# A change to a kernel

A Trainium2 kernel in Tile for eight cores. Each change is traced through the code before it is run; then its result is given, and at the end why.

## The inputs

From the reference program:

~~~python
D_MODEL = 2048
BATCH = 1
SEQ = 256
DEPTH = 2
N_MIXERS = 2
EPS = 1e-6
CHUNK = 128
GMLP_WIDTH = D_MODEL
GMLP_GROUP = 128
GMLP_GROUPS = GMLP_WIDTH // GMLP_GROUP
HEAD_DIM = 128
HEADS_PER_GROUP = D_MODEL // 256
DILATION_CONFIGS = ((128, 1), (512, 4), (2048, 16))
N_DIL = len(DILATION_CONFIGS)
ATTN_WIDTH = HEADS_PER_GROUP * HEAD_DIM
QKV_WIDTH = 3 * N_DIL * ATTN_WIDTH
ROT_DIM = HEAD_DIM // 4
ROPE_THETA = 500000.0
FFN_DIM = 5632
CONV_WIDTH = 3
kernel_name = "hybrid_gmlp_dilated_attn_convffn"
_drawn_inputs = setup_float32
def setup_float32(seed: int = 0) -> dict:
    key = jax.random.key(0)
    ks = jax.random.split(key, 24)
    n_a = (DEPTH + 1) // 2
    n_b = DEPTH // 2
    f32 = jnp.float32
    def dense(k, shape, fan_in):
        return jax.random.normal(k, shape, f32) * (fan_in ** -0.5)
    def gain(k, shape):
        return 1.0 + 0.02 * jax.random.normal(k, shape, f32)
    return {
        "x": jax.random.normal(ks[0], (BATCH, SEQ, D_MODEL), f32),
        "a_ln": gain(ks[1], (n_a, D_MODEL)),
        "a_w_in": dense(ks[2], (n_a, D_MODEL, 2 * GMLP_WIDTH), D_MODEL),
        "a_sgu_ln_g": gain(ks[3], (n_a, GMLP_WIDTH)),
        "a_sgu_ln_b": 0.02 * jax.random.normal(ks[4], (n_a, GMLP_WIDTH), f32),
        "a_w_s": dense(ks[5], (n_a, GMLP_GROUPS, CHUNK, CHUNK), CHUNK),
        "a_b_s": gain(ks[6], (n_a, GMLP_GROUPS, CHUNK)),
        "a_w_out": dense(ks[7], (n_a, GMLP_WIDTH, D_MODEL), GMLP_WIDTH),
        "b_ln": gain(ks[8], (n_b, D_MODEL)),
        "b_w_qkv": dense(ks[9], (n_b, D_MODEL, QKV_WIDTH), D_MODEL),
        "b_w_o": dense(ks[10], (n_b, ATTN_WIDTH, D_MODEL), ATTN_WIDTH),
        "ffn_ln": gain(ks[11], (DEPTH, D_MODEL)),
        "ffn_w_gate": dense(ks[12], (DEPTH, D_MODEL, FFN_DIM), D_MODEL),
        "ffn_w_up": dense(ks[13], (DEPTH, D_MODEL, FFN_DIM), D_MODEL),
        "ffn_conv_w": dense(ks[14], (DEPTH, CONV_WIDTH, FFN_DIM), CONV_WIDTH),
        "ffn_conv_b": 0.02 * jax.random.normal(ks[15], (DEPTH, FFN_DIM), f32),
        "ffn_w_down": dense(ks[16], (DEPTH, FFN_DIM, D_MODEL), FFN_DIM),
        "final_ln": gain(ks[17], (D_MODEL,)),
    }
def setup_float32(seed=0):
    import zlib
    import numpy as np
    out = dict(_drawn_inputs(seed))
    spreads = {}
    factors = {'a_ln': 3.035,
     'a_sgu_ln_g': 7.091,
     'a_sgu_ln_b': 6.998,
     'a_b_s': 4.583,
     'b_ln': 8.0,
     'ffn_ln': 3.277,
     'ffn_conv_b': 4.669,
     'final_ln': 2.82}
    for name, (base, spread) in spreads.items():
        noise = np.random.default_rng([zlib.crc32(name.encode()), seed]).standard_normal(out[name].shape)
        drawn = base * np.exp(spread * noise) if base else spread * noise
        out[name] = __import__('jax').numpy.asarray(drawn.astype(out[name].dtype))
    for name, factor in factors.items():
        out[name] = (out[name] * factor).astype(out[name].dtype)
    return out
def setup_inputs():
    return {k: jnp.asarray(v).astype(jnp.bfloat16) for k, v in setup_float32(0).items()}
~~~

## The kernel

This version passes the check below.

~~~python
import heapq
import numpy as np
import ml_dtypes
import concourse.bass as bass
from concourse import mybir
BF = mybir.dt.bfloat16
FH = mybir.dt.float16
F32 = mybir.dt.float32
ALU = mybir.AluOpType
ACT = mybir.ActivationFunctionType
AX = mybir.AxisListType
G8 = [list(range(8))]
ALL = ("core_a", "core_b", "hbm")
NEG = -1.0e30
def input_shard_spec():
    return {
        "a_sgu_ln_g": (None, ALL),
        "a_sgu_ln_b": (None, ALL),
        "a_w_s": (None, ALL, None, None),
        "a_b_s": (None, ALL, None),
        "a_w_out": (None, None, ALL),
        "b_ln": (None, ALL),
        "b_w_o": (None, None, ALL),
        "ffn_ln": (None, ALL),
        "ffn_w_gate": (None, None, ALL),
        "ffn_w_up": (None, None, ALL),
        "ffn_conv_w": (None, None, ALL),
        "ffn_conv_b": (None, ALL),
        "ffn_w_down": (None, ALL, None),
    }
def _consts():
    q = np.arange(128)[:, None]
    k = np.arange(128)[None, :]
    allow = [
        q >= k,
        (q >= k) & ((q - k) % 4 == 0),
        (q >= k) & ((q - k) % 16 == 0),
        k >= q,
        (q - k) % 4 == 0,
        (q - k) % 16 == 0,
    ]
    masks = np.concatenate([np.where(a, 0.0, NEG) for a in allow], axis=1)
    ident = np.eye(128)
    rot = np.zeros((128, 32))
    for i in range(16):
        rot[i + 16, i] = -1.0
        rot[i, i + 16] = 1.0
    cb = np.concatenate([masks, ident, rot], axis=1).astype(ml_dtypes.bfloat16)
    pos = np.arange(256, dtype=np.float32)
    inv = np.float32(500000.0) ** (-np.arange(0, 32, 2, dtype=np.float32) / np.float32(32))
    ang = (pos[:, None] * inv[None, :]).astype(np.float32)
    cs = np.zeros((32, 512), np.float32)
    cs[:16, :256] = np.cos(ang).T
    cs[16:, :256] = np.cos(ang).T
    cs[:16, 256:] = np.sin(ang).T
    cs[16:, 256:] = np.sin(ang).T
    tril = np.where(k >= q, 1.0, 0.0)
    p = np.arange(128)
    blk = (p[:, None] // 8 == p[None, :] // 8).astype(np.float32)
    cf = np.concatenate([np.eye(128), blk, tril], axis=1).astype(np.float32)
    return cb, cs.astype(np.float16), cf
class Sched:
    def __init__(self):
        self.clk = 0.0
        self.q = []
        self.n = 0
        self.busy = False
    def push(self, t, gen):
        self.n += 1
        heapq.heappush(self.q, (t, self.n, gen))
    def step(self, t, gen):
        self.busy = True
        d = next(gen, None)
        self.busy = False
        if d is not None:
            self.push(t + d, gen)
    def run_due(self):
        while self.q and self.q[0][0] <= self.clk:
            t, _, gen = heapq.heappop(self.q)
            self.step(t, gen)
    def adv(self, dt):
        self.clk += dt
        if not self.busy:
            self.run_due()
    def until(self, t):
        while self.q and self.q[0][0] <= t:
            self.clk = max(self.clk, self.q[0][0])
            t0, _, gen = heapq.heappop(self.q)
            self.step(t0, gen)
        self.clk = max(self.clk, t)
    def need(self, cond):
        while not cond():
            t, _, gen = heapq.heappop(self.q)
            self.clk = max(self.clk, t)
            self.step(t, gen)
    def drain(self):
        while self.q:
            t, _, gen = heapq.heappop(self.q)
            self.clk = max(self.clk, t)
            self.step(t, gen)
def kernel(tc, ins, outs):
    nc = tc.nc
    out = outs[0]
    cb_np, cs_np, cf_np = _consts()
    cb_d = nc.inline_tensor(cb_np, name="cb")
    cs_d = nc.inline_tensor(cs_np, name="cs")
    cf_d = nc.inline_tensor(cf_np, name="cf")
    pid = nc.sync.partition_id()
    from contextlib import ExitStack
    with ExitStack() as es:
        P = es.enter_context(tc.sbuf_pool(name="main", bufs=1))
        T2 = es.enter_context(tc.sbuf_pool(name="t2", bufs=2))
        PS = es.enter_context(tc.psum_pool(name="ps", bufs=6))
        PQ = es.enter_context(tc.psum_pool(name="pq", bufs=2))
        ET = mybir.EngineType
        es.enter_context(tc.manual_schedule(engines={ET.PE, ET.DVE, ET.Activation}))
        S = Sched()
        QD = 3.6
        LAT = [4.2]
        def mm(o, l, r, start, stop, cols, skip=True):
            nc.tensor.matmul(o, l, r, start=start, stop=stop, skip_group_check=skip)
            S.adv(cols * 0.000513)
        def spawn(gen):
            S.push(S.clk, gen)
            if not S.busy:
                S.run_due()
        xt = P.tile([128, 3, 2048], BF, name="xt", tag="wq")
        xo = P.tile([128, 2, 256], BF, name="xo")
        cb = P.tile([128, 928], BF, name="cbt")
        alr = P.tile([16, 128], BF, name="alr")
        cf = P.tile([128, 384], F32, name="cft")
        prm = P.tile([13, 704], BF, name="prm")
        bsB = P.tile([128, 2, 128], BF, name="bsB")
        ws = P.tile([128, 2, 128], BF, name="ws")
        gf = P.tile([128, 256], BF, name="gf")
        cs = P.tile([32, 512], FH, name="cst")
        nc.vector.memset(prm[:], 0.0)
        nc.sync.dma_start(out=xt[:, 0, :], in_=ins["x"][0, 0:128, :])
        nc.scalar.dma_start(out=cb[:, 768:928], in_=cb_d[:, 768:928])
        nc.scalar.dma_start(out=alr[:], in_=ins["a_ln"][0, :].rearrange("(t p) -> t p", p=128))
        nc.scalar.dma_start(out=cf[:], in_=cf_d[:, :])
        ident = cb[:, 768:896]
        idh = P.tile([128, 160], FH, name="idh")
        identh = idh[:, 0:128]
        identf = cf[:, 0:128]
        blk8 = cf[:, 128:256]
        flight = []
        def wload(out_ap, in_ap, depth=3):
            d = nc.sync.dma_start(out=out_ap, in_=in_ap)
            if len(flight) >= depth:
                tc.add_manual_dep(d.ins, flight[-depth].ins.name,
                                  mybir.DependencyInfo(mybir.DependencyClass.Sync, mybir.DependencyReason.DATA),
                                  reason="load pacing")
            flight.append(d)
        wA = P.tile([128, 12288], BF, name="wA", tag="wA")
        win = wA[:, 0:8192].rearrange("p (k n) -> p k n", n=512)
        wout = wA[:, 8192:12288].rearrange("p (k n) -> p k n", n=256)
        nc.gpsimd.dma_start(out=prm[8:9, 0:256], in_=ins["a_sgu_ln_g"][:, :])
        nc.gpsimd.dma_start(out=prm[9:10, 0:256], in_=ins["a_sgu_ln_b"][:, :])
        nc.gpsimd.dma_start(out=prm[11:13, 0:256], in_=ins["ffn_ln"][:, :])
        nc.gpsimd.dma_start(out=prm[10:11, 0:256], in_=ins["b_ln"][:, :])
        def act_params():
            nc.scalar.dma_start(out=ws[:], in_=ins["a_w_s"][0].rearrange("g t s -> t g s"))
            nc.scalar.dma_start(out=bsB[:], in_=ins["a_b_s"][0, :, :].partition_broadcast(128))
            nc.scalar.dma_start(out=prm[0:6, :], in_=ins["ffn_conv_w"][:, :, :].rearrange("l w c -> (l w) c"))
            nc.scalar.dma_start(out=prm[6:8, :], in_=ins["ffn_conv_b"][:, :])
        for part in (1, 0):
            for c in range(4):
                src = ins["a_w_in"][0, c * 512:(c + 1) * 512, bass.ds(pid * 256 + part * 2048, 256)]
                wload(win[:, c * 4:(c + 1) * 4, part * 256:(part + 1) * 256],
                      src.rearrange("(k p) n -> p k n", p=128), depth=4)
            if part == 1:
                nc.sync.dma_start(out=xt[:, 1, :], in_=ins["x"][0, 128:256, :])
                nc.sync.dma_start(out=xo[:], in_=ins["x"][0, :, bass.ds(pid * 256, 256)].rearrange(
                    "(h p) f -> p h f", p=128))
        for c in range(4):
            wload(wout[:, c * 4:(c + 1) * 4, :],
                  ins["a_w_out"][0, c * 512:(c + 1) * 512, :].rearrange("(k p) n -> p k n", p=128))
        def load_gu(l, views, order, depth=3):
            for j, c in order:
                    wv, k0 = views[c]
                    nm = ("ffn_w_gate", "ffn_w_up")[j]
                    wload(wv[:, k0:k0 + 2, j, :],
                          ins[nm][l, c * 256:(c + 1) * 256, :].rearrange("(k p) n -> p k n", p=128), depth=depth)
        def load_d(l, wv):
            for c in (5, 0, 1, 2, 3, 4):
                r0 = c * 128 if c < 5 else 576
                wload(wv[:, c, :], ins["ffn_w_down"][l, r0:r0 + 128, :], depth=2)
        wG = P.tile([128, 16 * 1408], BF, name="wG", tag="wG")
        gu0 = wG[:].rearrange("p (k two n) -> p k two n", two=2, n=704)
        gu0v = [(gu0, 2 * c) for c in range(8)]
        load_gu(0, gu0v, [(j, c) for j in range(2) for c in range(8)])
        wDt = P.tile([128, 6 * 2048], BF, name="wDt", tag="wD")
        wd0 = wDt[:].rearrange("p (k n) -> p k n", n=2048)
        load_d(0, wd0)
        nc.sync.dma_start(out=cb[:, 0:768], in_=cb_d[:, 0:768])
        nc.sync.dma_start(out=cs[:], in_=cs_d[:, :])
        nc.sync.dma_start(
            out=gf[:], in_=ins["final_ln"][:].rearrange("(c f) -> c f", c=8).partition_broadcast(16))
        wq = P.tile([128, 16, 9, 128], BF, name="wq", tag="wq")
        for sec in (3, 4, 5, 0, 1, 2, 6, 7, 8):
            for c in range(2):
                src = ins["b_w_qkv"][0, c * 1024:(c + 1) * 1024, bass.ds(pid * 128 + sec * 1024, 128)]
                wload(wq[:, c * 8:(c + 1) * 8, sec, :], src.rearrange("(k p) n -> p k n", p=128), depth=2)
        wo = P.tile([128, 8, 256], BF, name="wo")
        for c in range(2):
            wload(wo[:, c * 4:(c + 1) * 4, :],
                  ins["b_w_o"][0, c * 512:(c + 1) * 512, :].rearrange("(k p) n -> p k n", p=128))
        wA2 = P.tile([128, 12288], BF, name="wA2", tag="wA")
        gu1a = wA2[:, 0:8 * 1408].rearrange("p (k two n) -> p k two n", two=2, n=704)
        wD2 = P.tile([128, 6 * 2048], BF, name="wD2", tag="wD")
        gu1b = wD2[:, 0:8 * 1408].rearrange("p (k two n) -> p k two n", two=2, n=704)
        gu1v = [(gu1a, 2 * c) for c in range(4)] + [(gu1b, 2 * c) for c in range(4)]
        load_gu(1, gu1v, [(j, c) for c0 in (0, 4) for j in range(2) for c in range(c0, c0 + 4)])
        wG2 = P.tile([128, 16 * 1408], BF, name="wG2", tag="wG")
        wd1 = wG2[:, 0:6 * 2048].rearrange("p (k n) -> p k n", n=2048)
        load_d(1, wd1)
        warm = P.tile([128, 1], F32, name="warm")
        nc.vector.memset(warm[:], 0.0)
        nc.scalar.activation(warm[:], warm[:], ACT.Gelu_apprx_tanh)
        onesf = P.tile([128, 128], F32, name="onesf")
        nc.vector.memset(onesf[:], 1.0)
        onesb128 = P.tile([128, 128], BF, name="onesb128")
        nc.vector.memset(onesb128[:], 1.0)
        neghalf = P.tile([128, 1], F32, name="neghalf")
        nc.vector.memset(neghalf[:], -0.5)
        nc.vector.tensor_copy(idh[:], cb[:, 768:928])
        def rank_gather(stream, recv, send, repeat="R p f -> S p R f"):
            with tc.collective(replica_groups=G8, shared_outs=[recv], sems=1, stream=stream) as cc:
                inc = cc.remote_dma_broadcast_einops(recv, send, remote_sem=cc.sems[0], repeat=repeat)
                cc.wait_inc(cc.sems[0], inc, acquire=[recv])
        def rank_a2a(stream, recv, send, pat):
            with tc.collective(replica_groups=G8, shared_outs=[recv], sems=1, stream=stream) as cc:
                inc = cc.remote_dma_broadcast_einops(recv, send, remote_sem=cc.sems[0], rearrange=pat)
                cc.wait_inc(cc.sems[0], inc, acquire=[recv])
        def rsq(out_ap, in_ap, scale):
            nc.vector.tensor_scalar(out_ap, in_ap, scale, 1e-6, ALU.mult, ALU.add)
            nc.gpsimd.tensor_tensor(out_ap, out_ap, neghalf[:], ALU.pow)
        def p2(name):
            return T2.tile([128, 8, 128], FH, name=name, tag="p2", bufs=6)
        hT = [P.tile([128, 2, 128], F32, name=f"hT{h}") for h in range(2)]
        act = [P.tile([128, 6, 128], FH, name=f"act{h}") for h in range(2)]
        for h in range(2):
            nc.gpsimd.memset(act[h][0:64, 5, :], 0.0)
        class Cur:
            def __init__(self):
                self.g = [None, None]
                self.gT = [0.0, 0.0]
                self.sq = [None, None]
                self.rs = self.rB = None
        cur = [Cur(), Cur()]
        prT = P.tile([128, 6, 16], F32, name="prT")
        wsT = P.tile([128, 2, 128], BF, name="wsT")
        E = P.tile([128, 2, 128], F32, name="E")
        def pc(row, c=0):
            return prT[:, c, row:row + 1]
        KORD = [(2 * (k % 8) + k // 8) for k in range(16)]
        def kt(C, i):
            t = i // 8
            if i % 8 == 0:
                S.need(lambda: C.g[t] is not None)
                if not S.busy:
                    S.until(C.gT[t])
            return C.g[t][:, i % 8, :]
        def bcr(C, n):
            S.need(lambda: C.rB is not None)
            return C.rB[:].unsqueeze(1).to_broadcast([128, n, 128])
        def ag_piece(C, h, t, src):
            g = p2("gat")
            rank_gather(f"d{h}{t}", g[:], src)
            C.g[t] = g
            C.gT[t] = S.clk + LAT[0]
        def stats_tail(C, rs, slack=0.0):
            rsq(rs[:], rs[:], 1.0 / 2048)
            yield 0.9
            dg = T2.tile([128, 128], F32, name="dg", tag="f512", bufs=2)
            nc.vector.tensor_scalar(dg[:], identf, rs[:], None, ALU.mult)
            C.rs = rs
            yield 0.7 + slack
            pb = PQ.tile([128, 128], F32, name="pb", tag="pq")
            mm(pb[:], onesf[:], dg[:], True, True, 400)
            rB = T2.tile([128, 128], F32, name="rB", tag="rB", bufs=3)
            nc.scalar.copy(rB[:], pb[:])
            C.rB = rB
        def send_first(C, h, gcol):
            sn = T2.tile([128, 128], FH, name="snd", tag="snd", bufs=8)
            nc.scalar.activation(sn[:], hT[h][:, 0, :], ACT.Copy, scale=gcol)
            ag_piece(C, h, 0, sn[:])
            sq = T2.tile([128, 128], BF, name="sq", tag="snd", bufs=8)
            nc.scalar.activation(sq[:], hT[h][:, 0, :], ACT.Square)
            C.sq[0] = sq
        def send_second(C, h, gcol, slack=0.0):
            sq = T2.tile([128, 128], BF, name="sq", tag="snd", bufs=8)
            nc.scalar.activation(sq[:], hT[h][:, 1, :], ACT.Square)
            sn = T2.tile([128, 65], F32, name="snx", tag="snx", bufs=2)
            nc.scalar.activation(sn[:, 0:64].bitcast(FH), hT[h][:, 1, :], ACT.Copy, scale=gcol)
            yield 1.0 + slack * 0.6
            pss = PQ.tile([128, 1], F32, name="pss", tag="pq")
            mm(pss[:], C.sq[0][:], onesb128[:, 0:1], True, False, 4)
            mm(pss[:], sq[:], onesb128[:, 0:1], False, True, 4)
            nc.vector.tensor_copy(sn[:, 64:65], pss[:])
            g = T2.tile([128, 8, 65], F32, name="gax", tag="gax", bufs=3)
            rank_gather(f"d{h}1", g[:], sn[:])
            C.g[1] = g[:, :, 0:64].bitcast(FH)
            C.gT[1] = S.clk + LAT[0]
            yield LAT[0] + slack * 0.6
            rs = T2.tile([128, 1], F32, name="rs", tag="rs", bufs=4)
            nc.vector.tensor_reduce(rs[:], g[:, :, 64:65].rearrange("p r o -> p (r o)"), AX.X, ALU.add)
            yield from stats_tail(C, rs, slack)
        alT = P.tile([128, 16], F32, name="alT")
        pal = PQ.tile([128, 16], BF, name="pal", tag="pq")
        nc.tensor.transpose(pal[:], alr[:], ident[0:16, 0:16])
        nc.vector.tensor_copy(alT[:], pal[:])
        alTv = alT[:].rearrange("p (r t) -> p t r", t=2)
        def x_stats(C, h):
            sv = T2.tile([128, 1], F32, name="sv", tag="sv", bufs=4)
            nc.scalar.activation(xt[:, 2, :], xt[:, h, :], ACT.Square, accum_out=sv[:])
            yield 2.0
            yield from stats_tail(C, sv)
        def x_stage(h):
            C = cur[h]
            for t in range(2):
                pt = PS.tile([128, 8, 128], BF, name="ptx", tag="ps")
                for r in range(8):
                    k = 2 * r + t
                    nc.tensor.transpose(pt[:, r, :], xt[:, h, k * 128:(k + 1) * 128], ident)
                    S.adv(0.1)
                g = p2("xT")
                nc.vector.tensor_tensor(g[:], pt[:], alTv[:, t, :].unsqueeze(2).to_broadcast([128, 8, 128]), ALU.mult)
                C.g[t] = g
                C.gT[t] = S.clk + 1.2
        uT = [None, None]
        uvg = [Cur(), Cur()]
        def v_chain(C, h, pv):
            v = T2.tile([128, 256], F32, name="vg", tag="f1k", bufs=4)
            nc.scalar.activation(v[:], pv[:], ACT.Gelu_apprx_tanh, scale=C.rs[:])
            st = T2.tile([128, 6], F32, name="vst", tag="vst")
            nc.vector.bn_stats(st[:], v[:])
            vst = T2.tile([128, 8, 6], F32, name="vsr", tag="vsr")
            rank_gather(f"q{h}", vst[:], st[:])
            yield 1.0 + QD
            mv = T2.tile([128, 2], F32, name="mv", tag="mv")
            nc.vector.bn_aggr(mv[:], vst[:].rearrange("p r s -> p (r s)"))
            rv = T2.tile([128, 1], F32, name="rv", tag="rv")
            rsq(rv[:], mv[:, 1:2], 1.0)
            yield 0.9
            vh = T2.tile([128, 256], FH, name="vh", tag="b512", bufs=5)
            nc.vector.tensor_scalar(vh[:], v[:], mv[:, 0:1], rv[:], ALU.subtract, ALU.mult)
            while uT[h] is None or not prepped:
                yield 0.3
            yield 0.6
            for g in range(2):
                pm = PQ.tile([128, 128], F32, name="pm", tag="pq")
                mm(pm[:], vh[:, g * 128:(g + 1) * 128], wsT[:, g, :], True, True, 128)
                mx = T2.tile([128, 128], F32, name="mx", tag="f512", bufs=2)
                us = T2.tile([128, 128], FH, name="uvs", tag="snd", bufs=8)
                nc.vector.scalar_tensor_tensor(mx[:], pm[:], pc(8, g), E[:, g, :], ALU.mult, ALU.add)
                nc.vector.tensor_tensor(us[:], mx[:], uT[h][:, g, :], ALU.mult)
                ag_piece(uvg[h], h, g, us[:])
        def v_stage(h):
            C = cur[h]
            pv = PS.tile([128, 256], F32, name="pv", tag="ps")
            for i, k in enumerate(KORD):
                mm(pv[:], kt(C, i), win[:, k, 256:512], i == 0, i == 15, 256)
            S.need(lambda: C.rs is not None)
            spawn(v_chain(C, h, pv))
        def u_stage(h):
            C = cur[h]
            pu = PS.tile([128, 2, 128], F32, name="pu", tag="ps")
            for i, k in enumerate(KORD):
                for t in range(2):
                    mm(pu[:, t, :], win[:, k, t * 128:(t + 1) * 128], kt(C, i), i == 0 and t == 0, i == 15, 128)
            us = T2.tile([128, 2, 128], F32, name="us", tag="f1k", bufs=4)
            nc.vector.tensor_tensor(us[:], pu[:], bcr(C, 2), ALU.mult)
            u = T2.tile([128, 2, 128], F32, name="uT", tag="f1k", bufs=4)
            nc.scalar.activation(u[:], us[:], ACT.Gelu_apprx_tanh)
            uT[h] = u
        def out_piece(h, t, po, grow, C):
            nc.vector.tensor_tensor(hT[h][:, t, :], po[:], hT[h][:, t, :], ALU.add)
            if t == 0:
                send_first(C, h, pc(grow, 0))
        def out_stage(h):
            C = Cur()
            for t in range(2):
                po = PS.tile([128, 128], F32, name="po", tag="ps")
                for i in range(16):
                    mm(po[:], wout[:, KORD[i], t * 128:(t + 1) * 128], kt(uvg[h], i), i == 0, i == 15, 128)
                out_piece(h, t, po, 11, C)
            cur[h] = C
            spawn(send_second(C, h, pc(11, 1)))
        prepped = []
        def prep():
            pp = PQ.tile([128, 6, 16], BF, name="pp", tag="pq")
            for c in range(6):
                n = 128 if c < 5 else 64
                nc.tensor.transpose(pp[0:n, c, 0:13], prm[:, c * 128:c * 128 + n], ident[0:13, 0:13])
            nc.vector.tensor_copy(prT[:, 0:5, 0:13], pp[:, 0:5, 0:13])
            nc.vector.tensor_copy(prT[0:64, 5, 0:13], pp[0:64, 5, 0:13])
            pw = PQ.tile([128, 2, 128], BF, name="pw", tag="pq")
            for g in range(2):
                nc.tensor.transpose(pw[:, g, :], ws[:, g, :], ident)
            for g in range(2):
                nc.vector.tensor_tensor(wsT[:, g, :], pw[:, g, :], cf[:, 256:384], ALU.mult)
            pr = PQ.tile([128, 2, 128], F32, name="pr", tag="pq")
            for g in range(2):
                nc.tensor.matmul(pr[:, g, :], onesb128[:], wsT[:, g, :], start=True, stop=True)
            for g in range(2):
                nc.vector.scalar_tensor_tensor(E[:, g, :], pr[:, g, :], pc(9, g), bsB[:, g, :], ALU.mult, ALU.add)
            prepped.append(1)
        spawn(x_stats(cur[0], 0))
        act_params()
        x_stage(0)
        v_stage(0)
        spawn(x_stats(cur[1], 1))
        x_stage(1)
        v_stage(1)
        for h in range(2):
            for t in range(2):
                pt = PQ.tile([128, 128], BF, name="pt", tag="pq")
                nc.tensor.transpose(pt[:], xo[:, h, t * 128:(t + 1) * 128], ident)
                nc.scalar.copy(hT[h][:, t, :], pt[:])
        prep()
        u_stage(0)
        u_stage(1)
        out_stage(0)
        out_stage(1)
        def new_gate(l):
            gt = P.tile([128, 6, 258], F32, name=f"gate{l}", tag="gate")
            nc.gpsimd.memset(gt[:, :, 0:2], 0.0)
            return gt
        def conv(C, h, l, gt, cv, sl, cs_, pb):
            off = 2 + h * 128
            while C.rB is None or (cs_[0] and not C.evac):
                yield 0.1
            nc.vector.tensor_tensor(gt[:, cs_[0]:cs_[-1] + 1, off:off + 128], pb[:], bcr(C, len(cs_)), ALU.mult)
            C.evac = 1
            for c in cs_:
                n = 128 if c < 5 else 64
                nc.scalar.activation(cv[0:n, c, :], gt[0:n, c, off:off + 128], ACT.Identity,
                                     scale=pc(l * 3 + 2, c)[0:n], bias=pc(6 + l, c)[0:n])
                for w in (1, 0):
                    nc.vector.scalar_tensor_tensor(cv[0:n, c, :], gt[0:n, c, off + w - 2:off + w + 126],
                                                   pc(l * 3 + w, c)[0:n], cv[0:n, c, :], ALU.mult, ALU.add)
                yield 0.6
            c0, c1 = cs_[0], min(cs_[-1] + 1, 5)
            nc.scalar.activation(sl[:, c0:c1, :], cv[:, c0:c1, :], ACT.Silu)
            if cs_[-1] == 5:
                nc.scalar.activation(sl[64:128, 5, :], cv[0:64, 5, :], ACT.Silu)
            yield 0.8
            if cs_[-1] == 5:
                nc.vector.tensor_tensor(act[h][64:128, 5, :], sl[64:128, 5, :], gt[64:128, 5, off:off + 128], ALU.mult)
            nc.vector.tensor_tensor(sl[:, c0:c1, :], sl[:, c0:c1, :], bcr(C, c1 - c0), ALU.mult)
            C.convs.add(cs_[0])
        def up_evac(C, h, pC, sl, c0, n):
            while not C.convs >= ({0} if c0 == 0 else {0, 4}):
                yield 0.1
            nc.vector.tensor_tensor(act[h][:, c0:c0 + n, :], pC[:, 0:n, :], sl[:, c0:c0 + n, :], ALU.mult)
            C.acts += 1
        def gate_up(h, l, gt, wviews):
            C = cur[h]
            C.convs = set()
            C.acts = C.evac = 0
            off = 2 + h * 128
            def wk(k, j, lo, hi):
                wv, k0 = wviews[k // 2]
                return wv[:, k0 + k % 2, j, lo:hi]
            def bank(ps, j, cs_):
                n = 0
                for i0 in (0, 8):
                    for ci, c in enumerate(cs_):
                        for i in range(i0, i0 + 8):
                            mm(ps[:, ci, :], wk(KORD[i], j, c * 128, (c + 1) * 128), kt(C, i), n == 0, i == 15, 128)
                            n += 1
            cv = T2.tile([128, 6, 128], F32, name="cv", tag="cv", bufs=1)
            sl = T2.tile([128, 6, 128], FH, name="sl", tag="sl", bufs=1)
            pA = PS.tile([128, 4, 128], F32, name="pA", tag="ps")
            bank(pA, 0, (0, 1, 2, 3))
            spawn(conv(C, h, l, gt, cv, sl, (0, 1, 2, 3), pA))
            pB = PS.tile([128, 2, 128], F32, name="pB", tag="ps")
            bank(pB, 0, (4,))
            for i in range(16):
                for jj in range(2):
                    mm(pB[jj * 64:(jj + 1) * 64, 1, :], wk(KORD[i], jj, 640, 704), kt(C, i), False, i == 15, 64)
            spawn(conv(C, h, l, gt, cv, sl, (4, 5), pB))
            for c0, n in ((0, 3), (3, 2)):
                pC = PS.tile([128, 3, 128], F32, name="pC", tag="ps")
                bank(pC, 1, tuple(range(c0, c0 + n)))
                spawn(up_evac(C, h, pC, sl, c0, n))
            S.need(lambda: C.acts == 2)
        def reduce8(rcv):
            a = T2.tile([128, 4, 128], FH, name="ra", tag="ra")
            nc.vector.tensor_tensor(a[:], rcv[:, 0:4, :], rcv[:, 4:8, :], ALU.add)
            b = T2.tile([128, 2, 128], FH, name="rb", tag="b512", bufs=5)
            nc.vector.tensor_tensor(b[:], a[:, 0:2, :], a[:, 2:4, :], ALU.add)
            c = T2.tile([128, 128], FH, name="rc", tag="snd", bufs=8)
            nc.vector.tensor_tensor(c[:], b[:, 0, :], b[:, 1, :], ALU.add)
            return c
        KD = (5, 0, 1, 2, 3, 4)
        def red_chain(C, h, t, rcv, grow):
            yield LAT[0] + 0.3
            c = reduce8(rcv)
            nc.vector.tensor_tensor(hT[h][:, t, :], hT[h][:, t, :], c[:], ALU.add)
            if t == 0:
                send_first(C, h, pc(grow, 0))
            else:
                yield from send_second(C, h, pc(grow, 1), 2.5)
        def down_T(h, wd, grow):
            C = Cur()
            cur[h] = C
            for t in range(2):
                snd = T2.tile([128, 8, 128], FH, name="dsn", tag="dsn", bufs=2)
                for b in range(2):
                    pb = PS.tile([128, 4, 128], F32, name="pdn", tag="ps")
                    n = 0
                    for k in KD:
                        for m in range(4):
                            c0 = ((b * 4 + m) * 2 + t) * 128
                            mm(pb[:, m, :], wd[:, k, c0:c0 + 128], act[h][:, k, :], n == 0, k == KD[-1], 128)
                            n += 1
                    (nc.scalar.copy if b % 2 == 0 else nc.vector.tensor_copy)(snd[:, b * 4:(b + 1) * 4, :], pb[:])
                rcv = p2("rcv")
                rank_a2a(f"d{h}{t}", rcv[:], snd[:], "R p S f -> S p R f")
                spawn(red_chain(C, h, t, rcv, grow))
        gate0 = new_gate(0)
        gate_up(0, 0, gate0, gu0v)
        down_T(0, wd0, 10)
        gate_up(1, 0, gate0, gu0v)
        down_T(1, wd0, 10)
        KT = P.tile([128, 3, 256], FH, name="KT")
        V = P.tile([128, 2, 384], FH, name="V")
        QT = [T2.tile([128, 3, 128], FH, name="QT", tag="QT") for _ in range(2)]
        vdone = [0, 0]
        kdone = [0, 0]
        def qk_part(h, s0):
            C = cur[h]
            pb = PS.tile([128, 3, 128], F32, name="pqk", tag="ps")
            n = 0
            for i0 in (0, 8):
                for c in range(3):
                    for i in range(i0, i0 + 8):
                        mm(pb[:, c, :], wq[:, KORD[i], s0 + c, :], kt(C, i), n == 0, i == 15, 128)
                        n += 1
            return C, pb
        def rope(h, src, dst, then=None):
            C, pb = src
            while C.rB is None:
                yield 0.1
            qs = T2.tile([128, 3, 128], FH, name="qs", tag="qs")
            nc.vector.tensor_tensor(qs[:], pb[:], bcr(C, 3), ALU.mult)
            cosb = cs[:, h * 128:(h + 1) * 128].unsqueeze(1).to_broadcast([32, 3, 128])
            sinb = cs[:, 256 + h * 128:256 + (h + 1) * 128].unsqueeze(1).to_broadcast([32, 3, 128])
            t2 = T2.tile([32, 3, 128], FH, name="t2_", tag="t1", bufs=2)
            nc.vector.tensor_tensor(t2[:], qs[0:32], cosb, ALU.mult)
            nc.vector.tensor_copy(dst, qs[:])
            yield 0.8
            pr_ = PQ.tile([32, 3, 128], F32, name="prt", tag="pq")
            mm(pr_[:], idh[:, 128:160], qs[:], True, True, 384)
            t1 = T2.tile([32, 3, 128], FH, name="t1", tag="t1", bufs=2)
            nc.vector.tensor_tensor(t1[:], pr_[:], sinb, ALU.mult)
            nc.vector.tensor_tensor(dst[0:32], t1[:], t2[:], ALU.add)
            if then:
                yield 1.2
                yield from then
            else:
                kdone[h] = 1
        def v_part(h):
            C = cur[h]
            pv = PS.tile([128, 384], F32, name="pvv", tag="ps")
            for i in range(16):
                mm(pv[:], kt(C, i), wq[:, KORD[i], 6:9, :], i == 0, i == 15, 384)
            nc.scalar.activation(V[:, h, :], pv[:], ACT.Copy, scale=C.rs[:])
            vdone[h] = 1
        SC = 128.0 ** -0.5
        def attn(h):
            nb = h + 1
            while not kdone[h]:
                yield 0.2
            mb = T2.tile([128, 2], F32, name="mb", tag="mb")
            ps_l = []
            for j in range(nb):
                pb = PS.tile([128, 3, 128], F32, name="psc", tag="ps")
                mo = 0 if j == h else 384
                mm(pb[:], ident, cb[:, mo:mo + 384], True, False, 384)
                for g in range(3):
                    mm(pb[:, g, :], QT[h][:, g, :], KT[:, g, j * 128:(j + 1) * 128], False, g == 2, 128)
                nc.vector.tensor_reduce(mb[:, j:j + 1], pb[:].rearrange("p g k -> p (g k)"), AX.X, ALU.max)
                ps_l.append(pb)
            nm = T2.tile([128, 1], F32, name="nm", tag="nm")
            if nb == 2:
                nc.vector.tensor_tensor(nm[:], mb[:, 0:1], mb[:, 1:2], ALU.max)
                nc.vector.tensor_scalar(nm[:], nm[:], -SC, None, ALU.mult)
            else:
                nc.vector.tensor_scalar(nm[:], mb[:, 0:1], -SC, None, ALU.mult)
            den = T2.tile([128, 2], F32, name="den", tag="den")
            pe = T2.tile([128, 6, 128], FH, name="pe", tag="b1536", bufs=2)
            for j in range(nb):
                nc.scalar.activation(pe[:, j * 3:(j + 1) * 3, :], ps_l[j][:], ACT.Exp, bias=nm[:], scale=SC,
                                     accum_out=den[:, j:j + 1])
            yield 2.0
            if nb == 2:
                nc.vector.tensor_tensor(den[:, 0:1], den[:, 0:1], den[:, 1:2], ALU.add)
            nc.vector.reciprocal(den[:, 0:1], den[:, 0:1])
            nc.vector.tensor_scalar(pe[:, 0:3 * nb, :], pe[:, 0:3 * nb, :], den[:, 0:1], None, ALU.mult)
            while not vdone[h]:
                yield 0.2
            yield 1.2 if nb == 2 else 0.8
            ptp = PS.tile([128, 6, 128], FH, name="ptp", tag="ps")
            for j in range(3 * nb):
                nc.tensor.transpose(ptp[:, j, :], pe[:, j, :], identh)
                S.adv(0.1)
            pT = T2.tile([128, 6, 128], FH, name="pT", tag="b1536", bufs=2)
            nc.vector.tensor_copy(pT[:, 0:3 * nb, :], ptp[:, 0:3 * nb, :])
            yield 1.0 if nb == 2 else 0.7
            po = PQ.tile([128, 128], F32, name="po_", tag="pq")
            n = 0
            for j in range(nb):
                for g in range(3):
                    mm(po[:], V[:, j, g * 128:(g + 1) * 128], pT[:, j * 3 + g, :], n == 0, n == 3 * nb - 1, 128)
                    n += 1
            ob = T2.tile([128, 128], FH, name="ob", tag="snd", bufs=8)
            nc.scalar.copy(ob[:], po[:])
            og = p2("og")
            rank_gather(f"d{h}0", og[:], ob[:])
            yield LAT[0] + 0.5
            C = Cur()
            cur[h] = C
            pos = [PS.tile([128, 128], F32, name="po", tag="ps") for t in range(2)]
            for t in range(2):
                for i in range(8):
                    mm(pos[t][:], wo[:, i, t * 128:(t + 1) * 128], og[:, i, :], i == 0, i == 7, 128)
                out_piece(h, t, pos[t], 12, C)
            hb = T2.tile([128, 2, 128], FH, name="hb", tag="b512", bufs=5)
            nc.gpsimd.tensor_copy(hb[:], hT[h][:])
            yield from send_second(C, h, pc(12, 1), 0.5 if h == 0 else 2.5)
            pt = PQ.tile([128, 256], FH, name="pt", tag="pq")
            for t in range(2):
                nc.tensor.transpose(pt[:, t * 128:(t + 1) * 128], hb[:, t, :], identh)
            rsn = T2.tile([128, 256], FH, name="rsn", tag="b512", bufs=5)
            nc.scalar.copy(rsn[:], pt[:])
            rf = T2.tile([128, 256], FH, name="resf", tag="resf")
            rank_a2a(f"q{h}", rf[:], rsn[:], "R (S a) f -> S (a R) f")
            resf[h] = rf
        resf = [None, None]
        olds = [cur[0], cur[1]]
        for h in range(2):
            kq = qk_part(h, 3)
            spawn(rope(h, kq, KT[:, :, h * 128:(h + 1) * 128]))
            qq = qk_part(h, 0)
            spawn(rope(h, qq, QT[h][:], then=attn(h)))
            v_part(h)
        S.need(lambda: cur[0] is not olds[0])
        def final_bufs():
            wF = P.tile([128, 16 * 9 * 128], FH, name="wF", tag="wq")
            dsnf = [[wF[:, (h * 2 + j) * 1024:(h * 2 + j + 1) * 1024].rearrange("p (c f) -> p c f", c=8)
                     for j in range(2)] for h in range(2)]
            rcvf = [[wF[:, 4096 + (h * 2 + j) * 1024:4096 + (h * 2 + j + 1) * 1024].rearrange("p (c f) -> p c f", c=8)
                     for j in range(2)] for h in range(2)]
            fint = [wF[:, 8192 + h * 2048:8192 + (h + 1) * 2048].bitcast(BF).rearrange("p (r f) -> p r f", r=8)
                    for h in range(2)]
            return dsnf, rcvf, fint
        dsnf, rcvf, fint = final_bufs()
        def fin_red(h, j, red, ssq):
            yield LAT[0] + (2.0 if h == 0 else 0.0)
            c = reduce8(rcvf[h][j])
            while resf[h] is None:
                yield 0.3
            nc.vector.tensor_tensor(red[:, j, :], c[:], resf[h][:, j * 128:(j + 1) * 128], ALU.add)
            junk = T2.tile([128, 128], BF, name="junk", tag="snd", bufs=8)
            nc.scalar.activation(junk[:], red[:, j, :], ACT.Square, accum_out=ssq[:, j:j + 1])
            if j == 0:
                return
            yield 2.6 if h == 1 else 4.0
            nc.vector.tensor_tensor(ssq[:, 0:1], ssq[:, 0:1], ssq[:, 1:2], ALU.add)
            pq_ = PQ.tile([128, 1], F32, name="pfs", tag="pq")
            mm(pq_[:], blk8, ssq[:, 0:1], True, True, 4)
            rf = T2.tile([128, 1], F32, name="rf", tag="rf")
            rsq(rf[:], pq_[:], 1.0 / 2048)
            yield 0.9
            fo = T2.tile([128, 256], BF, name="fo", tag="b512", bufs=5)
            nc.vector.scalar_tensor_tensor(fo[:], red[:].rearrange("p j f -> p (j f)"), rf[:], gf[:], ALU.mult, ALU.mult)
            rank_gather(f"q{h}", fint[h], fo[:])
            yield 5.0
            for r in range(8):
                o = out[0, h * 128 + r * 16:h * 128 + (r + 1) * 16, :].rearrange("a (c f) -> (a c) f", c=8)
                (nc.sync if r % 2 == 0 or h == 0 else nc.scalar).dma_start(out=o, in_=fint[h][:, r, :])
        def down_final(h, wd):
            red = T2.tile([128, 2, 128], F32, name="red", tag="f1k", bufs=4)
            ssq = T2.tile([128, 2], F32, name="ssq", tag="ssq")
            wv = wd.rearrange("p k (c j f) -> p k j c f", c=8, j=2)
            for j in range(2):
                snd = dsnf[h][j]
                for b in range(2):
                    pb = PS.tile([128, 4, 128], F32, name="pdf", tag="ps")
                    for k in KD:
                        mm(pb[:], act[h][:, k, :], wv[:, k, j, b * 4:(b + 1) * 4, :], k == KD[0], k == KD[-1], 512)
                    (nc.scalar.copy if b % 2 == 0 else nc.vector.tensor_copy)(snd[:, b * 4:(b + 1) * 4, :], pb[:])
                rank_a2a(f"d{h}{j}", rcvf[h][j], snd, "R (S a) c f -> S (a c) R f")
                spawn(fin_red(h, j, red, ssq))
        LAT[0] = 3.4
        gate1 = new_gate(1)
        gate_up(0, 1, gate1, gu1v)
        down_final(0, wd1)
        S.need(lambda: cur[1] is not olds[1])
        gate_up(1, 1, gate1, gu1v)
        down_final(1, wd1)
        S.drain()
~~~

## The check

Each version is built for the chip and then run in the instruction-level simulator with its race detector on. The run must end, and the outputs must be finite and agree with the reference within bounds. A version can fail by a data race, a semaphore race, a deadlock, NaN or inf, wrong values, a read of memory that it has not written, or a refusal by the build. The simulator fills memory that was never written with NaN and refuses most reads of bytes that still belong to an earlier tile. Tile gives a tile its slot at its first write; tiles of one tag take their slots in the order in which the code first writes them, while other ready work may be reordered; a deadlock over slots is found when the kernel is built.

## Change 1, to the kernel above

~~~diff
--- before.py
+++ after.py
@@ -113,7 +113,7 @@
         PS = es.enter_context(tc.psum_pool(name="ps", bufs=6))
         PQ = es.enter_context(tc.psum_pool(name="pq", bufs=2))
         ET = mybir.EngineType
-        es.enter_context(tc.manual_schedule(engines={ET.PE, ET.DVE, ET.Activation}))
+        es.enter_context(tc.manual_schedule(engines={ET.PE, ET.DVE, ET.Activation, ET.SP}))
         S = Sched()
         QD = 3.6
         LAT = [4.2]
@@ -387,7 +387,7 @@
                     mm(po[:], wout[:, KORD[i], t * 128:(t + 1) * 128], kt(uvg[h], i), i == 0, i == 15, 128)
                 out_piece(h, t, po, 11, C)
             cur[h] = C
-            spawn(send_second(C, h, pc(11, 1)))
+            spawn(send_second(C, h, pc(11, 1), 2.0 * h))
         prepped = []
         def prep():
             pp = PQ.tile([128, 6, 16], BF, name="pp", tag="pq")
@@ -438,10 +438,13 @@
                 n = 128 if c < 5 else 64
                 nc.scalar.activation(cv[0:n, c, :], gt[0:n, c, off:off + 128], ACT.Identity,
                                      scale=pc(l * 3 + 2, c)[0:n], bias=pc(6 + l, c)[0:n])
+            yield 1.0
+            for c in cs_:
+                n = 128 if c < 5 else 64
                 for w in (1, 0):
                     nc.vector.scalar_tensor_tensor(cv[0:n, c, :], gt[0:n, c, off + w - 2:off + w + 126],
                                                    pc(l * 3 + w, c)[0:n], cv[0:n, c, :], ALU.mult, ALU.add)
-                yield 0.6
+                yield 0.5
             c0, c1 = cs_[0], min(cs_[-1] + 1, 5)
             nc.scalar.activation(sl[:, c0:c1, :], cv[:, c0:c1, :], ACT.Silu)
             if cs_[-1] == 5:
@@ -500,6 +503,7 @@
             yield LAT[0] + 0.3
             c = reduce8(rcv)
             nc.vector.tensor_tensor(hT[h][:, t, :], hT[h][:, t, :], c[:], ALU.add)
+            yield 1.3
             if t == 0:
                 send_first(C, h, pc(grow, 0))
             else:
@@ -549,12 +553,12 @@
             nc.vector.tensor_tensor(qs[:], pb[:], bcr(C, 3), ALU.mult)
             cosb = cs[:, h * 128:(h + 1) * 128].unsqueeze(1).to_broadcast([32, 3, 128])
             sinb = cs[:, 256 + h * 128:256 + (h + 1) * 128].unsqueeze(1).to_broadcast([32, 3, 128])
-            t2 = T2.tile([32, 3, 128], FH, name="t2_", tag="t1", bufs=2)
-            nc.vector.tensor_tensor(t2[:], qs[0:32], cosb, ALU.mult)
             nc.vector.tensor_copy(dst, qs[:])
             yield 0.8
             pr_ = PQ.tile([32, 3, 128], F32, name="prt", tag="pq")
             mm(pr_[:], idh[:, 128:160], qs[:], True, True, 384)
+            t2 = T2.tile([32, 3, 128], FH, name="t2_", tag="t1", bufs=2)
+            nc.vector.tensor_tensor(t2[:], qs[0:32], cosb, ALU.mult)
             t1 = T2.tile([32, 3, 128], FH, name="t1", tag="t1", bufs=2)
             nc.vector.tensor_tensor(t1[:], pr_[:], sinb, ALU.mult)
             nc.vector.tensor_tensor(dst[0:32], t1[:], t2[:], ALU.add)
@@ -665,14 +669,15 @@
             while resf[h] is None:
                 yield 0.3
             nc.vector.tensor_tensor(red[:, j, :], c[:], resf[h][:, j * 128:(j + 1) * 128], ALU.add)
+            yield 1.3
             junk = T2.tile([128, 128], BF, name="junk", tag="snd", bufs=8)
             nc.scalar.activation(junk[:], red[:, j, :], ACT.Square, accum_out=ssq[:, j:j + 1])
             if j == 0:
                 return
-            yield 2.6 if h == 1 else 4.0
-            nc.vector.tensor_tensor(ssq[:, 0:1], ssq[:, 0:1], ssq[:, 1:2], ALU.add)
+            yield 1.0 if h == 1 else 2.5
             pq_ = PQ.tile([128, 1], F32, name="pfs", tag="pq")
-            mm(pq_[:], blk8, ssq[:, 0:1], True, True, 4)
+            mm(pq_[:], blk8, ssq[:, 0:1], True, False, 4)
+            mm(pq_[:], blk8, ssq[:, 1:2], False, True, 4)
             rf = T2.tile([128, 1], F32, name="rf", tag="rf")
             rsq(rf[:], pq_[:], 1.0 / 2048)
             yield 0.9
@@ -680,9 +685,10 @@
             nc.vector.scalar_tensor_tensor(fo[:], red[:].rearrange("p j f -> p (j f)"), rf[:], gf[:], ALU.mult, ALU.mult)
             rank_gather(f"q{h}", fint[h], fo[:])
             yield 5.0
-            for r in range(8):
-                o = out[0, h * 128 + r * 16:h * 128 + (r + 1) * 16, :].rearrange("a (c f) -> (a c) f", c=8)
-                (nc.sync if r % 2 == 0 or h == 0 else nc.scalar).dma_start(out=o, in_=fint[h][:, r, :])
+            for r0 in (0, 4):
+                o = out[0, h * 128 + r0 * 16:h * 128 + (r0 + 4) * 16, :].rearrange(
+                    "(r a) (c f) -> (a c) r f", r=4, c=8)
+                (nc.sync if r0 == 0 or h == 0 else nc.scalar).dma_start(out=o, in_=fint[h][:, r0:r0 + 4, :])
         def down_final(h, wd):
             red = T2.tile([128, 2, 128], F32, name="red", tag="f1k", bufs=4)
             ssq = T2.tile([128, 2], F32, name="ssq", tag="ssq")
@@ -693,7 +699,11 @@
                     pb = PS.tile([128, 4, 128], F32, name="pdf", tag="ps")
                     for k in KD:
                         mm(pb[:], act[h][:, k, :], wv[:, k, j, b * 4:(b + 1) * 4, :], k == KD[0], k == KD[-1], 512)
-                    (nc.scalar.copy if b % 2 == 0 else nc.vector.tensor_copy)(snd[:, b * 4:(b + 1) * 4, :], pb[:])
+                    if h == 1 and b == 1:
+                        nc.scalar.copy(snd[:, 4:6, :], pb[:, 0:2, :])
+                        nc.vector.tensor_copy(snd[:, 6:8, :], pb[:, 2:4, :])
+                    else:
+                        (nc.scalar.copy if b % 2 == 0 else nc.vector.tensor_copy)(snd[:, b * 4:(b + 1) * 4, :], pb[:])
                 rank_a2a(f"d{h}{j}", rcvf[h][j], snd, "R (S a) c f -> S (a c) R f")
                 spawn(fin_red(h, j, red, ssq))
         LAT[0] = 3.4
~~~

### Trace

1. Hunks in order.
 - `manual_schedule` gains `ET.SP`: the SP queue (all `nc.sync` DMAs) now follows code order.
 - `out_stage`: slack `2.0 * h` in `send_second`; touches when `snx`, `dg`, `rB` and the `pq` tiles are used.
 - `conv`: all ACT Identity writes of `cv` first, `yield 1.0`, then the DVE taps, with `yield 0.5`.
 - `red_chain`: `yield 1.3` before `send_first`/`send_second`.
 - `rope`: `t2` (tag `t1`, bufs=2) moves after the yield and after the rotation matmul.
 - `fin_red`: `yield 1.3`; the DVE add of `ssq` becomes two accumulating matmuls into `pq_`; shorter yield.
 - Output: eight DMAs per half become two of four blocks.
 - `down_final`: for h=1, b=1 one PSUM bank is copied half by ACT and half by DVE.

2. SP in code order: can a load wait on something behind itself? The SP order is xt half 0, `win` part 1, xt half 1, xo, `win` part 0, `wout`, `gu0`, `wd0`, masks/cs/gf, `wq`, `wo`, `wA2`, `wD2`, `wG2`, outputs.
 - `wq` shares tag `wq` with `xt` and waits for `x_stage(1)` and `x_stats(1)`. Those need xt, `alr`, `ident` and, ahead of them on PE and ACT, `v_stage(0)` with `win` part 1. All are earlier on SP or on the ACT DMA queue.
 - `wA2` waits for `out_stage(1)`, which needs `wout`, `win`, and parameters from ACT and Pool queues. `wout` and `win` are earlier on SP, and the parameters are on other queues, not behind SP.
 - `wD2` waits for `down_T(1, wd0)`, needing `gu0` and `wd0`; both earlier.
 - `wG2` waits for `gate_up(1, 0, ...)`, which precedes `down_T(1)`, so by then it is already free.
 - Attention needs `wq`, `wo`, masks, `cs`, all before `wA2`.
 - The outputs come last and depend only on compute fed by earlier loads.
 The pacing dependency `flight[-depth]` always points backwards on SP. No cycle arises from the printed DMAs.

3. Do the collectives put instructions on SP? A gather written after the loads would then be queued behind `wA2`, whose slot needs that same gather, a sure deadlock. `remote_dma_broadcast_einops` and `wait_inc` name no engine; the lines that choose it are not printed. The Trainium skill's GPSIMD Engine Reference says that engine can issue the instruction that triggers a collective, which makes SP unnecessary but does not exclude it. This stays as a residual risk.

4. Slack in `out_stage`. For h=1 the first yield is 1.0+1.2=2.2, the second 4.2+1.2, the `dg` wait 0.7+2.0. Could `dg` (tag `f512`, bufs=2) be starved? Its other user `mx` is in `v_chain`, finished before `uvg` was consumed; half 0's `dg` has slack 0. At most two are live. `C.sq[0]` sits in `snd` (8 slots) until the `pss` matmul; between them only the t=1 `sq` of the same half and a few others are allocated, well under eight. `gate_up(1, 0)` reads rB by waiting (`while C.rB is None`), so lateness is safe.

5. `conv`. Group (0,1,2,3): `gt[:, 0:4, off:off+128]` is written, then `cv` for c=0..3 by ACT, then taps w=1,0 for c=0, yield, ..., c=3. Each tap reads `gt[0:n, c, off+w-2:off+w+126]`; for h=0, off=2, it covers columns 1..128 and 0..127; columns 0,1 were zeroed. For h=1, off=130, columns 128,129 come from half 0. Group (4,5) uses n=64 for c=5 in both loops, since `n` is recomputed. Silu follows the last tap. ACT-to-DVE order on `cv` is a tracked tile dependency.
 `cv` and `sl` have one slot: can the next half write first? `S.need(lambda: C.acts == 2)` holds `gate_up` until both evacuations are written, and the second waits on `C.convs >= {0, 4}`. Closed.

6. Could PSUM be held longer by the slower conv? In `gate_up(0, 1)` the live `ps` tiles are at most pA, pB, pC, pC. The concurrent `attn(1)` takes two `psc` (max and Exp in one step), later one `ptp`, later two `pos`. The peak is at most 4+2=6 of 6. Each attention step writes its last read before it yields, so no holder waits for a later allocation. `down_final` allocates only after acts reaches 2.

7. `red_chain`. t=0 is spawned one block of 2·24 matmuls of 128 columns (about 3.15) before t=1; both get the same +1.3, so `C.sq[0]` is set before `send_second` reads it. `c` is consumed before the yield.
 `v_part` uses `C.rs[:]` without a wait. Relative to the t=1 gather: `gT` is +4.2, `C.rs` is set at +4.2+1.5+0.9=6.6. K's second half runs from 4.2 to 5.8, Q to about 8.9, V to about 12. `C.rs` exists. The new 1.3 shifts both sides alike.

8. `rope`. Now `t2` and `t1` are both allocated after the yield, and the step runs with `S.busy` set, so `mm` cannot interleave another generator. Two slots suffice for each pair, and the pair ends at `dst[0:32]`. `qs` (2 slots) is held over one 0.8 yield: K0 and Q0 wake near +9.8, K1 is spawned after V0 and another 3.15, about +15. No third is live. `t2` reads `qs`, not `dst`, so the earlier `tensor_copy(dst, qs)` does not alter it. Values are equal to before.

9. `fin_red`. Is `ssq[:, 0:1]` written before its matmul? j=0 is spawned first. If both poll for `resf[h]` at 0.3 steps, j=0 adds at most 0.3 after j=1, its Square comes at +1.3, while j=1's matmul comes at +1.3+1.0. So the ACT write of column 0 precedes in code. The first matmul has start=True, the second False into the same column of the same `pq_`; per the Trainium skill's PSUM page the first clears bits and overwrites, the second adds where the bit is set. No other group opens in between in that bank. blk8·s0 + blk8·s1 equals blk8·(s0+s1). Both moving operands, `ssq[:, 0:1]` and `ssq[:, 1:2]`, are fp32 in SBUF with one column each, as the old matmul had. `red` (f1k, 4 slots) takes two slots in the end phase.

10. Output DMA. For r0=4, h=1 the rows are 192..255. `"(r a) (c f) -> (a c) r f"` with r=4, c=8 gives a=16, f=256. (a c) merges since a's stride 2048 = 8·256, giving step 256, count 128; r steps 16·2048. The shape is [128, 4, 256]. `fint[h][:, 4:8, :]` is [128, 4, 256], with partition = a·8+c as before. The SBUF side steps partitions only in dim 0. Rows 0..63 and 64..127 of a half are disjoint.

11. The split copy. ACT reads `pb[:, 0:2, :]` and DVE reads `pb[:, 2:4, :]` of one bank. The Trainium skill's PSUM page says even two reads by different engines collide in one bank and quadrant. Is anything ordering them? Tile's bank tracker serializes any same-bank pair of two engines within a tensor; `pb` is one tile, so DVE waits for ACT. Destinations 4:6 and 6:8 are disjoint, with 0:4 from b=0, so all eight chunks are written before the `rank_a2a`. fp32 PSUM to fp16 SBUF is legal on both engines.

12. Weighing: no fault follows from the printed lines. The riskiest new access is the split bank read, closed by the same-bank serialization of step 11. The larger uncertainty is the SP order: printed DMAs form no cycle by step 2, with the collectives' engine unseen. Forecast: it passes, with a deadlock as the main alternative.

Verdict before the run: it passes the check (chance of passing: 80 in 100).

### Result

The version passed the check.

## Why change 1 passed

A near version deadlocked:

~~~text
concourse.bass_interp.DeadlockException: Deadlock detected!
Tile t1_1773 (needed by I-1774, InstTensorTensor from kernel.py::563) is waiting for a slot of tag 't1' (without tag= or offset=, a tile's tag is its name) of pool 't2' (bufs=2); all of that tag's slots are held by t2__1746, t2__1765.
Tile wF_1823 (needed by I-2159, InstRemoteDMABroadcastHostgenTriggerAnt from kernel.py::233) is waiting for a slot of tag 'wq' of pool 'main' (bufs=1); all of that tag's slots are held by wq_172.
If the tiles on a line above must be live at the same time, raise bufs= for their tag or give some of them another tag.
[cut]
~~~

From that version to this one:

~~~diff
--- before.py
+++ after.py
@@ -554,10 +554,10 @@
             cosb = cs[:, h * 128:(h + 1) * 128].unsqueeze(1).to_broadcast([32, 3, 128])
             sinb = cs[:, 256 + h * 128:256 + (h + 1) * 128].unsqueeze(1).to_broadcast([32, 3, 128])
-            t2 = T2.tile([32, 3, 128], FH, name="t2_", tag="t1", bufs=2)
-            nc.vector.tensor_tensor(t2[:], qs[0:32], cosb, ALU.mult)
             nc.vector.tensor_copy(dst, qs[:])
             yield 0.8
             pr_ = PQ.tile([32, 3, 128], F32, name="prt", tag="pq")
             mm(pr_[:], idh[:, 128:160], qs[:], True, True, 384)
+            t2 = T2.tile([32, 3, 128], FH, name="t2_", tag="t1", bufs=2)
+            nc.vector.tensor_tensor(t2[:], qs[0:32], cosb, ALU.mult)
             t1 = T2.tile([32, 3, 128], FH, name="t1", tag="t1", bufs=2)
             nc.vector.tensor_tensor(t1[:], pr_[:], sinb, ALU.mult)
~~~

The version holds because `t2` and `t1`, both with `tag="t1", bufs=2`, are first written in one unbroken stretch of `rope`, after `yield 0.8`. Two slots serve one pair at a time. The pair's last reader, `dst[0:32]`, is written in code before another generator can claim a slot.

The near version writes `t2` before the yield. If the K and Q generators of a half both pass that line before either resumes, two `t2_` tiles hold both slots. The first resumer's `t1` then needs a slot, and `t2` is freed only after the add that reads that same `t1`. DVE follows code order, so the wait never ends. The message shows exactly this: `t1_1773` waits, held by `t2__1746` and `t2__1765`. The `wF_1823` line follows from it, since `wq` stays held. Which half it was is not named; likely half 1, whose K and Q can both be waiting on `C.rB`.

The kernel before the change also wrote `t2` early. It passed because there the code order put each `t1` before the next `t2`, by the modelled clock alone. The new `yield 1.3` in `red_chain` makes `rB` later by that much, likely enough for both to wake together. Step 11's shared-bank read is ordered by Tile's bank tracking.

On a chip. No chip run of this version is shown, and a pass in the simulator leaves that open.

The trace in hindsight. The forecast was right. Step 8 decided it: its opening fact, that `t2` and `t1` are taken after the yield and the step is not interrupted, is the true one, though it did not say what the old position risked.

Step 8 is false in "K0 and Q0 wake near +9.8". By the modelled clock, half 0's `rB` comes about 18.1 after `down_T(0)`, while `gate_up(1)` and `down_T(1)` alone take about 17.9 and K0 ends 3.15 later, near 21. K0 runs at once and Q0 about 3.15 after it; the half that can wake together is half 1. Its "about +15" for K1 is false for the same reason: K1 ends past +22 on that count.

Step 7 is false in "The new 1.3 shifts both sides alike", and for half 0 in "K's second half runs from 4.2". K0 starts on PE only after `gate_up(1)` and `down_T(1)`, which the 1.3 does not move, so its second half runs from near +11, while `C.rs` and `C.rB` do move by 1.3. The conclusion stands, since `C.rs` still comes well before V ends.

Step 3 rested on left-out lines. The pass settles, for the build and simulator, its doubt about a cycle through SP.

To carry over. When a change adds yields to generators that share a small tag, check whether any tile is claimed before a yield and freed only by a step that must claim another slot of that tag. Two generators paused there can hold every slot.
